# A change to a kernel

A Trainium2 kernel in raw Bass. Each change is traced through the code before it is run; then its result is given, and at the end why.

## The inputs

From the reference program:

~~~python
D_MODEL = 1024
BATCH = 1
SEQ = 256
DEPTH = 2
CHUNK = 64
Q_BLOCK = 128
HEAD_DIM = 64
FOX_HEADS = 8
FOX_DIM = FOX_HEADS * HEAD_DIM
GLA_HEADS = 4
GLA_DK = 64
GLA_DV = 128
GLA_QK = GLA_HEADS * GLA_DK
GLA_V = GLA_HEADS * GLA_DV
GLA_RANK = 16
GLA_TAU = 16.0
MIX_WIDTH = FOX_DIM + GLA_V
IN_COLS = 3 * FOX_DIM + FOX_HEADS + 2 * GLA_QK + 2 * GLA_V + GLA_RANK
S5_GROUP = 16
S5_GROUPS = D_MODEL // S5_GROUP
S5_STATE = 64
D_FF = 2816
N_EXPERTS = 8
TOP_K = 2
EXPERT_FF = 2816
N_EVEN = (DEPTH + 1) // 2
N_ODD = DEPTH // 2
EPS = 1e-6
N_MIXERS = 2
D_PLE = 256
RMS_EPS = 1e-6
SSD_EXPAND = 2
SSD_D_INNER = SSD_EXPAND * D_MODEL
SSD_HEAD_DIM = 64
SSD_HEADS = SSD_D_INNER // SSD_HEAD_DIM
SSD_GROUPS = 8
SSD_D_STATE = 128
SSD_CONV = 5
SSD_CHUNK = 128
SSD_BC = SSD_GROUPS * SSD_D_STATE
SSD_CONV_DIM = SSD_D_INNER + 4 * SSD_BC
SSD_IN_DIM = SSD_D_INNER + SSD_CONV_DIM + 2 * SSD_HEADS
GRID_W = 64
NA_HEAD_DIM = 64
NA_HEADS = D_MODEL // NA_HEAD_DIM
NA_WIN_ROWS = 8
def setup_inputs(seed=0):
    out = dict(first_inputs(seed))
    for name, value in second_inputs(seed + 1).items():
        if name != "x":
            out[name + "_2"] = value
    return out
def setup_inputs(seed=0):
    import zlib
    import numpy as np
    out = dict(_drawn_inputs(seed))
    spreads = {}
    factors = {'e_gla_b2': 8.0,
     'e_gla_norm': 3.807,
     'o_norm_mix': 6.099,
     'o_mod_mix_b': 3.305,
     'o_lam_re': 64.0,
     'o_log_dt': 2.887,
     'o_b_re': 3.283,
     'o_c_re': 2.778,
     'o_c_im': 3.23,
     'ffn1_norm_2': 4.876,
     'mix_norm_2': 2.843,
     'ffn2_norm_2': 7.508,
     'ple_norm_2': 58.613,
     'ple_post_norm_2': 44.857,
     'ssd_d_2': 64.0,
     'ssd_norm_2': 3.977,
     'na_q_norm_2': 28.363,
     'na_k_norm_2': 28.62,
     'na_rpb_2': 64.0,
     'ssd_conv_b_2': 5.815}
    for name, (base, spread) in spreads.items():
        noise = np.random.default_rng([zlib.crc32(name.encode()), seed]).standard_normal(out[name].shape)
        drawn = base * np.exp(spread * noise) if base else spread * noise
        out[name] = __import__('jax').numpy.asarray(drawn.astype(out[name].dtype))
    for name, factor in factors.items():
        out[name] = (out[name] * factor).astype(out[name].dtype)
    return out
~~~

## The kernel

This version passes the check below. Parts that the changes do not touch are left out, as marked.

~~~python
import math
from contextlib import ExitStack
import concourse.bass as bass
from concourse import mybir
F32 = mybir.dt.float32
F32R = mybir.dt.float32r
I32 = mybir.dt.int32
U32 = mybir.dt.uint32
ALU = mybir.AluOpType
ACT = mybir.ActivationFunctionType
P = 128
D = 1024
T = 256
FF = 2816
KD = D // P
KF = FF // P
COLS = 256
SETS = 3
# ... lines 19 to 23 left out
STAGE_UNITS = dict(
    mod_em=6, even_in=13, mod_om=6, s5_prep=0, even_out=2, even_ffn=15 + 3, s5_tab=0, s5_in=2, s5_glu=4, s5_out=3,
# ... lines 26 to 28 left out
class Unit:
    def __init__(self, c, v=0):
        self.c, self.v, self.r = c, v, c % SETS
    def at(self, d):
        return self.v * SETS + (self.c + d)
    def full(self):
        return self.v * 16 + 16 * (self.c // SETS + 1)
# ... lines 36 to 43 left out
def program(nc, A, out, stages=ORDER):
    base, n_units = {}, 0
    for name in stages:
        base[name] = n_units
# ... lines 48 to 51 left out
    def sb_both(name, shape):
        with nc.sbuf_tensor(name + "_r", shape, F32R) as rounded:
# ... lines 54 to 57 left out
    ring, ring_r = sb_both("ring", [P, 2 * SETS, 11 * COLS])
    xT = sb("xT", [P, KD, T])
    hT, hT_r = sb_both("hT", [P, KD, T])
    sq, sq_r = sb_both("sq", [P, KD, T])
# ... lines 62 to 80 left out
    ident = sb("ident", [P, P])
    ones = sb("ones", [P, T])
# ... lines 83 to 87 left out
    vrows = store_area[:, 72 * T:72 * T + 5 * P].rearrange("p (t q) -> p t q", q=P)
    vc = sb("vc", [P, 5, P])
    mods = sb("mods", [P, 4, 24])
    gains = sb("gains", [P, 4, KD])
    c_raw_cols = sb("c_raw_cols", [P, KD])
    csil = sb("csil", [P, KD])
    small = sb("small", [P, 128])
    banks = [ctx.enter_context(nc.psum_tensor(f"bank{i}", [P, 512], F32)) for i in range(8)]
    bank_sum, bank_x = banks[7], banks[6]
    slot_full = [sem(f"slot_full{i}") for i in range(2 * SETS)]
    unit_done = sem("unit_done")
    evac = sem("evac")
    silu_ready = sem("silu_ready")
    sq_ready, sum_ready, std_ready, h_ready = (sem(s) for s in ("sq_ready", "sum_ready", "std_ready", "h_ready"))
    x_ready = sem("x_ready")
    scaled = sem("scaled")
    const_ready = sem("const_ready")
    vec_in = sem("vec_in")
    x_in, c_in = sem("x_in"), sem("c_in")
    x_tr = sem("x_tr")
    vec_tr = sem("vec_tr")
# ... lines 109 to 111 left out
    mod_dve = sem("mod_dve")
# ... lines 113 to 162 left out
    where, vec_loads = {}, []
# ... lines 164 to 172 left out
    VEC_ROWS = (120, 77, 96, 120, 120)
# ... lines 174 to 199 left out
    def x_whole():
        head = {}
        at, now, nx, blocks = {}, (x_ready, 1), 1, KD - 2
        before = dict(even_in="em", even_ffn="ef", s5_in="om", moe="of", final="final", ffn1_0="ffn1_0", ssd_in="mix_0",
# ... lines 204 to 218 left out
    def slot(u, s, kk, rounded=False):
        return (ring_r if rounded else ring)[:, 2 * u.r + s, 0:kk * COLS].rearrange("p (k m) -> p k m", m=COLS)
    def repeat(eng, first, count, body, outer=0):
# ... lines 222 to 230 left out
    def area(first, n, width=T):
        return arena[:, first * T:(first + n) * T].rearrange("p (k t) -> p k t", t=width)
# ... lines 233 to 248 left out
    MIX_AT, EF_AT = (0, 1, 3, 5, 7, 9, 11), (2, 4, 6, 8, 10, 12)
# ... lines 250 to 296 left out
    HIGH, LOW = slice(0, P), slice(P, T)
# ... lines 298 to 317 left out
    dt_bank, pair_bank, turn_bank, cb_bank = banks[4], banks[4], banks[5], bank_sum
    def seg_parts(g, d, n):
        parts = []
        for j in range(2):
            hd, r = 2 * n + j, 32 * d + 4 * g + 2 * n + j
            seg = ssd_seg[g % 2][d][:, hd * 3 * P:(hd + 1) * 3 * P]
            row = (bank_x, turn_bank)[n][:, j * T:(j + 1) * T]
            if d == 0:
                parts += [(j, 0, seg[:, 0:T], row, r), (j, 1, seg[:, T:3 * P], row[:, P:T], r)]
            else:
                parts += [(j, 0, seg[:, 0:P], row[:, 0:P], r), (j, 1, seg[:, P:3 * P], row, r)]
        return parts
    ssd_seg = [[flat2(area(48, 6)), flat2(area(54, 6))], [flat2(area(63, 6)), flat2(area(69, 6))]]
    ssd_cb = [[t[:, 3 * P * d:3 * P * (d + 1)] for d in range(2)] for t in (std, rs)]
    ssd_x = [[flat2(sq[:, 4 * b + 2 * d:4 * b + 2 * d + 2, :]).rearrange("p (s f) -> p s f", s=2) for d in range(2)] for b in range(2)]
    run_rows, dt_rows = area(60, 1), area(61, 1)
    run_parts = store_area_r[:, 75 * T:76 * T]
    row_pick = store_area_r[:, 76 * T:76 * T + 64]
    run_cols = flat2(area(62, 1))[:, 0:P].rearrange("p (s r) -> p s r", s=2)
    dt_cols_t = flat2(area(62, 1))[:, P:2 * P].rearrange("p (s r) -> p s r", s=2)
# ... lines 338 to 340 left out
    na_q, na_k, na_v = area(0, 8), area(8, 8), area(16, 8, D)
    na_bias = flat2(area(24, 24)).rearrange("p (h r c) -> p h r c", h=16, c=64)
# ... lines 343 to 351 left out
    def gate_up_high(stage, u, s):
        last = (base[stage] + GU_UNITS - 1) % SETS
        return high_area(16 * ((u.r - last - 1) % SETS) + KD * s, KD)
    def down_high(i, s):
        return high_area(24 * (i % 2) + 11 * s, 11)
    WIDE = 2 * COLS
    DOWN_PARTS = ((0, 6), (6, 5))
    def gate_up_moe(u, k, rounded=True):
        return (ring_r if rounded else ring)[:, 2 * u.r:2 * u.r + 2, k * COLS:(k + 1) * COLS]
    def moe_set(n):
        return (base["moe"] + n) % SETS
    def high_place(u):
        return MOE_HIGH + (44, 22, 0)[(u.r - base["moe"]) % SETS]
    def gate_up_high_moe(u, s):
        return high_area(high_place(u) + KD * s, KD)
    def gate_up_high_pair(u, k):
        at = high_place(u) * T
        return store_area_r[:, at:at + 2 * KD * T].rearrange("p (s k m) -> p s k m", s=2, m=COLS)[:, :, k, :]
# ... lines 370 to 373 left out
    def gate_up_high_pair_256(i, k):
        at = high_place_256(i) * T
        return store_area_r[:, at:at + 2 * KD * T].rearrange("p (s k m) -> p s k m", s=2, m=COLS)[:, :, k, :]
# ... lines 377 to 380 left out
    def down_wide(u, rounded=False):
        return (ring_r if rounded else ring)[:, 2 * u.r:2 * u.r + 2, :].rearrange("p s f -> p (s f)").rearrange("p (j m) -> p j m", m=WIDE)
    def down_high_wide(i):
        at = (MOE_HIGH + 22 * (i % 2)) * T
        return store_area_r[:, at:at + 22 * T].rearrange("p (j m) -> p j m", m=WIDE)
    EVEN_SLOTS = 2 * GU_UNITS if has("even_ffn") else 0
    EVEN_H = KD if has("even_ffn") else 0
    def slots_before(stage, i):
        if stage == "moe":
            return i * 2 + EVEN_SLOTS
# ... lines 391 to 404 stand in the diff
        return [w[:, :, (n % 6) * 2 * COLS + s * COLS:(n % 6) * 2 * COLS + (s + 1) * COLS] for s in range(2)]
    def mod_weights(name):
        return A[name][0].rearrange("(p k) m -> p k m", p=P)
    def by_count(eng, expert):
        with eng.Fori(0, E_EXP) as e:
            n = eng.value_load(counts[0:1, bass.ds(e, 1)], min_val=0, max_val=T)
            with eng.If(n > P):
                expert(e, T)
            with eng.Else():
                expert(e, P)
    with nc.Block() as block:
# ... lines 416 to 429 stand in the diff
                sp.dma_start(d_rows[:, P:P + 2], A["ssd_d_2"].rearrange("a (j g) -> j (a g)", g=2)).then_inc(cols_in, 16)
                sp.dma_start(router[:, :, :], w3("o_router", 0)).then_inc(cols_in, 16)
                if has("s5_prep"):
                    for n, name in enumerate(("o_lam_re", "o_lam_im")):
                        sp.dma_start(prm(n), A[name][0].rearrange("(i g) q -> i (g q)", g=2)).then_inc(prm_in, 16)
                    sp.dma_start(prm(2, 2), A["o_log_dt"].rearrange("a (i g) -> i (a g)", g=2)).then_inc(prm_in, 16)
            def freed(u):
                if u.c >= SETS or not isinstance(u.v, int):
                    sp.wait_ge(unit_done, u.at(1 - SETS))
            def columns(stage, w, count=None, first=0):
                def body(u, i):
# ... lines 441 to 453 stand in the diff
                for s in range(2):
                    load(u, s, w[:, s * half:(s + 1) * half, i * COLS:(i + 1) * COLS])
            def rows_halved(first, w, count):
                for i in range(count):
                    rows_halved_unit(Unit(first + i), w, i)
            def modulation(u, n):
                freed(u)
                for s, w in enumerate(mod_columns(n)):
                    load(u, s, w)
            def s5_products(stage):
                w = w3(dict(s5_glu="o_w_glu", s5_out="o_w_o")[stage], 0)
                for st, at, kind, i in S5_UNITS:
                    if st == stage and kind == "mod":
                        modulation(Unit(base[stage] + at), i)
                    if st == stage and kind != "mod":
                        u = Unit(base[stage] + at)
                        freed(u)
                        for s in range(2):
                            load(u, s, w[:, :, (2 * i + s) * COLS:(2 * i + s + 1) * COLS])
            def even_ffn():
                for at, (kind, i) in enumerate(EF_UNITS):
                    u = Unit(base["even_ffn"] + at)
                    if kind == "gate":
                        freed(u)
                        for s, name in enumerate(("e_ffn_gate", "e_ffn_up")):
                            load(u, s, w3(name, 0)[:, :, i * COLS:(i + 1) * COLS])
# ... lines 480 to 483 left out
            def ffn(stage, w_gate, w_up, w_down):
                def body(u, i):
                    freed(u)
                    for s, w in enumerate((w_gate, w_up)):
                        load(u, s, w[:, :, bass.ds(i * COLS, COLS)])
                repeat(sp, base[stage], GU_UNITS, body)
# ... lines 490 to 493 left out
            def even_in():
                w, mod = w3("e_w_in", 0), mod_weights("e_mod_ffn_w")
                for at in range(STAGE_UNITS["even_in"]):
                    u = Unit(base["even_in"] + at)
                    freed(u)
                    if at in MIX_AT:
                        c0, n0, c1, n1 = EVEN[MIX_AT.index(at)]
                        load(u, 0, w[:, :, c0:c0 + n0])
                        load(u, 1, w[:, :, c1:c1 + n1])
                    else:
                        col = EF_AT.index(at) * 2 * COLS
                        for s in range(2):
# ... lines 506 to 512 stand in the diff
                    columns(stage, w3("e_w_o", 0))
                if stage == "even_ffn":
                    even_ffn()
                if stage == "mod_om":
                    for n in range(6):
# ... lines 518 to 520 left out
                if stage == "s5_in":
                    columns(stage, w3("o_w_in", 0))
                    sp.wait_ge(*X_AT["om"])
                    for n, name in enumerate(("o_b_re", "o_b_im")):
                        sp.dma_start(b_raw[n], A[name][0].rearrange("(i g) q k -> (g q) i k", g=2)).then_inc(raw_in, 16)
                    for n, name in enumerate(("o_c_re", "o_c_im")):
                        sp.dma_start(c_raw[n], A[name][0].rearrange("(m g) k q -> (g k) m q", g=8)).then_inc(raw_in, 16)
                if stage == "moe":
                    first = base[stage]
                    kinds = [A[n][0].rearrange("e (k p) m -> e p k m", p=P) for n in ("o_exp_gate", "o_exp_up", "o_exp_down")]
                    with sp.Fori(0, E_EXP) as e:
                        def expert_columns(n, col, rows=slice(0, KF)):
                            return kinds[n][bass.ds(e, 1), :, rows, col].rearrange("a p k m -> p (a k) m")
                        def body(u, i):
                            freed(u)
                            for s in range(2):
                                load(u, s, expert_columns(s, bass.ds(i * COLS, COLS), slice(0, KD)))
                        repeat(sp, first, GU_UNITS, body, outer=e * 5)
                        for i in range(DN_UNITS):
                            u = Unit(first + GU_UNITS + i, e * 5)
                            freed(u)
                            sp.sem_inc(down_freed, 1)
                            c, half = divmod(i, 2)
                            for s, (j, n) in enumerate(DOWN_PARTS):
                                sp.dma_start(down_wide(u)[:, j:j + n, :],
                                             expert_columns(2, slice(c * WIDE, (c + 1) * WIDE),
                                                            slice(11 * half + j, 11 * half + j + n))).then_inc(slot_full[2 * u.r + s], 16)
                if stage == "ssd_in":
                    w = w3("ssd_w_in_2", 0)
                    u = Unit(base[stage])
                    freed(u)
                    for s in range(2):
                        load(u, s, w[:, :, 8192 + NH * s:8192 + NH * (s + 1)])
                    for i, (kind, *tiles) in enumerate(SSD_UNITS):
                        u = Unit(base[stage] + 1 + i)
                        freed(u)
                        for s, tile in enumerate(tiles):
                            col = (2048 if kind == "conv" else 0) + tile * P
                            load(u, s, w[:, :, col:col + COLS])
                if stage == "ssd_out":
                    rows_halved(base[stage], w3("ssd_w_out_2", 0), 4)
                if stage == "na_in":
                    columns(stage, w3("na_w_qkv_2", 0))
                if stage == "na_out":
                    columns(stage, w3("na_w_out_2", 0))
                if stage[:5] in ("ffn1_", "ffn2_"):
                    ffn2(stage, stage[:4], int(stage[5]))
                if stage[:4] == "ple_":
                    columns(stage, w3("ple_w_proj_2", int(stage[4])), 2)
                    columns(stage, w3("ple_w_gate_2", int(stage[4])), 2, first=2)
            sp.wait_ge(cols_in, 16 * (len(COL_LOADS) + 3))
            if has("moe"):
                sp.wait_ge(down_freed, E_EXP * DN_UNITS)
            sp.wait_ge(out_cp, 4)
            sp.dma_start(out[0].rearrange("(a p) d -> p a d", p=P),
                         sq[:, :, :].rearrange("p k t -> p (k t)").rearrange("p (a d) -> p a d", a=2)).then_inc(out_done, 16)
            sp.wait_ge(out_done, 16)
        @block.gpsimd
        def _(pool):
# ... lines 580 to 586 left out
            fill(ident[:, :], 0.0)
            fill(ones[:, :], 1.0)
# ... lines 589 to 618 left out
            def s5_angles():
                pool.wait_ge(s5_cols, 1)
                for c in range(NS // 2):
# ... lines 622 to 626 left out
                    tally.up(nc.gpsimd.tensor_scalar(k, r2, MAGIC, None, ALU.add))
# ... lines 628 to 631 left out
            def s5_main():
# ... lines 633 to 635 left out
                for i in range(NS + 1):
                    if i < NS:
                        pool.wait_ge(bu_turned, i + 1)
                        t = s5_t[i % 2]
                        nc.gpsimd.tensor_tensor(t[:, 0, 0, :], t[:, 0, 0, :], t[:, 1, 1, :], ALU.add)
# ... lines 641 to 677 left out
        def _(pe):
            mm = nc.tensor.matmul
            pe.wait_ge(const_ready, 1)
            pe.wait_ge(x_in, 16)
            x_tok = sq[:, :, :].rearrange("p k t -> p (k t)").rearrange("p (a d) -> p a d", a=2)
            for b in range(4):
                for j in range(2):
                    k = 2 * b + j
                    for a in range(2):
# ... lines 687 to 698 stand in the diff
            def wide(u, kk, rhs, ready=None):
                banks_free(u)
                for s in range(2):
                    pe.wait_ge(slot_full[2 * u.r + s], u.full())
                    w = slot(u, s, kk)
                    for t in range(2):
# ... lines 705 to 710 left out
            def tokens_first(u, kk, lhs, width=COLS):
                banks_free(u)
                for s in range(2):
                    pe.wait_ge(slot_full[2 * u.r + s], u.full())
                    for a in range(2):
                        for k in range(kk):
                            i = mm(banks[2 * u.r + s][:, a * COLS:(a + 1) * COLS], lhs(k, a), slot(u, s, kk)[:, k, :],
                                   start=(k == 0), stop=(k == kk - 1))
                i.then_inc(unit_done, 1)
            def deep(u, kk, rhs, ready=None):
                banks_free(u)
                for s in range(2):
                    pe.wait_ge(slot_full[2 * u.r + s], u.full())
                for t in range(2):
                    for k in range(kk):
# ... lines 726 to 728 left out
                        i = mm(banks[2 * u.r][:, t * T:(t + 1) * T], slot(u, s, kk // 2)[:, j, t * P:(t + 1) * P], rhs(k),
                               start=(k == 0), stop=(k == kk - 1))
                i.then_inc(unit_done, 1)
            def norm(name):
                n = NORMS[name][0]
                for k in range(KD):
                    if k in (0, X_HEAD[name]):
                        pe.wait_ge(sq_ready, 2 * n + 1 + (k > 0))
                    i = mm(bank_sum[:, 0:T], ones[:, 0:P], sq[:, k, :], start=(k == 0), stop=(k == KD - 1))
# ... lines 738 to 741 left out
            def h(k):
                return hT[:, k, :]
            def mod_sums(u, parts, bank):
                for s in range(2):
                    for t in range(2):
                        i = mm(bank[:, 2 * s + t:2 * s + t + 1], parts[:, s, t * P:(t + 1) * P], ones[:, 0:1],
# ... lines 748 to 759 stand in the diff
                for s in range(2):
                    for t in range(2):
                        col = 4 * i + 2 * s + t
# ... lines 763 to 769 stand in the diff
                banks_free(u)
                pe.wait_ge(mod_dve, mod_count(n + 1))
                mod_sums(u, ring[:, 2 * u.r:2 * u.r + 2, 0:COLS], banks[2 * u.r])
            def even_ffn():
                norm("ef")
                first = base["even_ffn"]
                def gate_up(u, i):
                    banks_free(u)
                    for s in range(2):
                        high, low = even_high(s), slot(u, s, KD, rounded=True)
# ... lines 780 to 805 left out
            def ffn(stage, name):
# ... lines 807 to 820 left out
                def gate_up(u, i):
                    banks_free(u)
                    for s in range(2):
                        pe.wait_ge(w_low, slots_before(stage, i) + (s + 1))
                        high, low = gate_up_high(stage, u, s), slot(u, s, KD, rounded=True)
# ... lines 826 to 838 left out
                def down(i):
                    u = Unit(first + GU_UNITS + i)
                    banks_free(u)
                    pe.wait_ge(w_low, slots_before(stage, GU_UNITS + i) + 2)
                    for t in range(2):
                        cols = slice(t * P, (t + 1) * P)
                        w_hi = lambda k: down_high(i, k // 11)[:, k % 11, cols]
                        w_lo = lambda k: slot(u, k // 11, 11, rounded=True)[:, k % 11, cols]
# ... lines 847 to 900 left out
            def even_mixer():
# ... lines 902 to 906 left out
                for s, n in ((0, 8), (1, 16)):
                    pe.wait_ge(slot_full[2 * u.r + s], u.full())
# ... lines 909 to 1003 left out
            def moe():
# ... lines 1005 to 1027 left out
                mm(bank_sum[:, 16:24], ones[:, 0:P], chosen[1], start=False, stop=True).then_inc(pos_ready, 1)
# ... lines 1029 to 1144 left out
                def expert(e, n):
# ... lines 1146 to 1151 left out
                    for j in range(4):
# ... lines 1153 to 1156 left out
                        for t in range(2):
                            for a in range(2):
                                k = 2 * j + t
                                dst = (fetched_256 if n > P else fetched)[j][:, t * n:(t + 1) * n]
# ... lines 1161 to 1173 left out
            def ssd():
# ... lines 1175 to 1179 left out
                for s in range(2):
                    pe.wait_ge(slot_full[2 * u.r + s], u.full())
# ... lines 1182 to 1187 left out
                def quarter(t):
# ... lines 1189 to 1192 left out
                    if half == 0:
                        pe.wait_ge(slot_full[2 * u.r + s], u.full())
# ... lines 1195 to 1199 left out
                def columns():
                    pe.wait_ge(dt_ready, 1)
                    for n, rows in enumerate((run_rows, dt_rows)):
                        for s in range(2):
                            nc.tensor.transpose(bank_x[:, n * P + s * 64:n * P + s * 64 + 64], rows[0:64, 0, s * P:(s + 1) * P],
                                                ident[0:64, 0:64])
                    nc.tensor.transpose(bank_x[:, T:T + 16], d_rows[:, 0:P], ident[0:16, 0:16]).then_inc(dt_tr, 1)
# ... lines 1207 to 1320 left out
            def ple(stage):
                i = int(stage[4])
                pe.wait_ge(p_in, 16 * (i + 1))
                for f in range(2):
                    for a in range(2):
                        ins = nc.tensor.transpose(bank_x[:, f * T + a * P:f * T + (a + 1) * P],
                                                  p_tok[:, a, f * P:(f + 1) * P], ident[:, :])
# ... lines 1328 to 1335 left out
                for k in range(KD):
                    ins = mm(bank_sum[:, 0:T], ones[:, 0:P], sq[:, k, :], start=(k == 0), stop=(k == KD - 1))
                ins.then_inc(post_sum, 1)
                wide(Unit(base[stage] + 3), KD, h)
            for stage in stages:
                if stage == "mod_em":
                    mod_em()
                if stage == "even_in":
# ... lines 1344 to 1374 left out
            for b in range(4):
                a, half = divmod(b, 2)
                for j in range(4):
                    k = 4 * half + j
                    i = nc.tensor.transpose(banks[b][:, j * P:(j + 1) * P], xT[:, k, a * P:(a + 1) * P], ident[:, :])
                i.then_inc(out_tr, 1)
        @block.scalar
# ... lines 1382 to 1393 stand in the diff
                updates, value = X_AT[name]
                head = X_HEAD[name]
                if updates is not x_ready:
                    value -= 1
                se.wait_ge(updates, value)
                activation(sq[:, 0:head, :], xT[:, 0:head, :], ACT.Square).then_inc(sq_ready, 1)
                se.wait_ge(*X_AT[name])
                activation(sq[:, head:, :], xT[:, head:, :], ACT.Square).then_inc(sq_ready, 1)
# ... lines 1402 to 1404 left out
                activation(std[:, 0:T], bank_sum[:, 0:T], ACT.Sqrt, bias=small[:, 0:1], scale=1.0 / D).then_inc(std_ready, 1)
# ... lines 1406 to 1426 left out
            def high_part(u, s, kk, dst):
                se.wait_ge(slot_full[2 * u.r + s], u.full())
                activation(dst, slot(u, s, kk), ACT.Copy).then_inc(w_high, 1)
            def ffn(stage, name):
# ... lines 1431 to 1444 left out
                def step(u, i):
                    if u.c == first + GU_UNITS - 1:
                        down(0)
                    else:
                        se.wait_ge(unit_done, u.at(2 - SETS))
# ... lines 1450 to 1462 left out
            def silu(u):
                se.wait_ge(unit_done, u.at(1))
                if u.c >= SETS or not isinstance(u.v, int):
                    se.wait_ge(evac, u.at(1 - SETS))
                activation(silu_g[:, u.r, :], banks[2 * u.r][:, :], ACT.Silu).then_inc(silu_ready, 1)
            def store(stage, i, dst, func=ACT.Copy, scale=1.0, with_ef=0):
                u = Unit(base[stage] + i)
                se.wait_ge(unit_done, u.at(1))
                for s in range(2):
                    ins = activation(dst(s), banks[2 * u.r + s][:, :], func, scale=scale)
# ... lines 1473 to 1475 left out
            def by_half(v, s):
                return v[:, :, s * COLS:(s + 1) * COLS]
# ... lines 1478 to 1484 left out
            def softplus_of_minus_abs(x, p):
# ... lines 1486 to 1489 left out
                activation(x[1], x[1], ACT.Ln, bias=ones[0:p, 0:1]).then_inc(soft_ready, 1)
# ... lines 1491 to 1515 left out
            def even_mixer():
# ... lines 1517 to 1537 left out
                activation(soft[:, 0:2, :], soft[:, 0:2, :], ACT.Ln, bias=ones[:, 0:1]).then_inc(soft_ready, 1)
# ... lines 1539 to 1602 left out
            def moe():
# ... lines 1604 to 1612 left out
                def expert(e, n):
# ... lines 1614 to 1621 left out
                    for j in range(4):
                        se.wait_ge(gathered, e * 4 + (j + 1))
                        last = bank_sum if n > P else banks[2 * moe_set(0) + 1]
                        src = (banks[2 * moe_set(0)], banks[2 * moe_set(2)], banks[2 * moe_set(1)], last)[j][:, 0:2 * n]
                        activation(xg_r[:, 2 * j:2 * j + 2, 0:n], src.rearrange("p (k t) -> p k t", k=2),
                                   ACT.Copy).then_inc(gather_cp, 1)
                    def silu_units(u, i):
                        se.wait_ge(unit_done, u.at(1))
                        se.wait_ge(evac, u.at(1 - SETS))
# ... lines 1631 to 1633 left out
                    def step(u, i):
                        if isinstance(i, int) and i == GU_UNITS - 1:
                            down_high_parts(0, e)
                        else:
                            se.wait_ge(unit_done, u.at(0 if isinstance(i, int) and i == 0 else 2 - SETS))
# ... lines 1639 to 1682 left out
                def down_high_parts(i, e):
                    u = Unit(first + GU_UNITS + i, e * 5)
                    se.wait_ge(unit_done, u.at(-1))
                    for s, (j, m) in enumerate(DOWN_PARTS):
                        se.wait_ge(slot_full[2 * u.r + s], u.full())
                        activation(down_high_wide(i)[:, j:j + m, :], down_wide(u)[:, j:j + m, :], ACT.Copy).then_inc(w_high, 1)
                def hidden_high(u, i, e):
                    se.wait_ge(hid_turned, e * GU_UNITS + (i + 1))
                    dst = act_r[:, 2 * i:2 * i + 2, HIGH] if isinstance(i, int) else act_r[:, bass.ds(i * 2, 2), HIGH]
                    activation(dst, banks[2 * u.r + 1][:, 0:T].rearrange("p (k t) -> p k t", k=2), ACT.Copy).then_inc(hid_high, 1)
                by_count(se, expert)
            def ssd():
# ... lines 1695 to 1709 left out
                activation(run_rows[0:64, 0, :], run_rows[0:64, 0, :], ACT.Ln, bias=ones[0:64, 0:1]).then_inc(dt_soft, 1)
# ... lines 1711 to 1753 left out
                for half in range(2):
# ... lines 1755 to 1757 left out
                    activation(flat((sq, hT)[half][:, :, :]), arena[:, 8 * half * T:8 * (half + 1) * T], ACT.Square).then_inc(y_sq, 1)
                se.wait_ge(y_sum, 1)
                activation(std[:, 0:T], bank_sum[:, 0:T], ACT.Sqrt, bias=small[:, 0:1], scale=1.0 / 2048).then_inc(y_std, 1)
            def load_biases():
                for half, low in ((0, -2), (1, -3)):
                    for i in range(6):
                        src = bass.AP(tensor=A["na_rpb_2"].tensor, offset=(low + i + 7) * 31 + 15 - 63,
                                      ap=[[1, 64], [15 * 31, 16], [1, 64]])
                        nc.scalar.dma_start(na_bias[64 * half:64 * half + 64, :, i, :], src).then_inc(rpb_in, 16)
            def na():
# ... lines 1768 to 1776 left out
                for c in range(4):
                    u = Unit(first + c)
                    dst = (na_q, na_k)[c // 2]
# ... lines 1780 to 1782 left out
                    for s in range(2):
                        activation(flat(sq[:, 4 * (c % 2) + 2 * s:4 * (c % 2) + 2 * s + 2, :]), banks[2 * u.r + s][:, :], ACT.Square)\
                            .then_inc(qk_raw, 1)
                    nc.scalar.activation(flat(dst[:, 4 * (c % 2):4 * (c % 2) + 2, :]), banks[2 * u.r][:, :], ACT.Copy).then_inc(qk_sq, 1)
                    activation(flat(dst[:, 4 * (c % 2) + 2:4 * (c % 2) + 4, :]), banks[2 * u.r + 1][:, :], ACT.Copy).then_inc(evac, 1)
# ... lines 1788 to 1793 left out
            def ple(stage):
                i = int(stage[4])
                nc.scalar.dma_start(p_tok, A["p_2"][i, 0].rearrange("(a p) m -> p a m", p=P)).then_inc(p_in, 16)
                def turned():
                    se.wait_ge(p_tr, i + 1)
                    activation(flat(pT), bank_x[:, :], ACT.Copy).then_inc(p_cp, 1)
# ... lines 1800 to 1803 left out
                activation(sq[:, :, :], act[:, 8:16, :], ACT.Square).then_inc(post_sq, 1)
# ... lines 1805 to 1811 left out
                activation(std[:, 0:T], bank_sum[:, 0:T], ACT.Sqrt, bias=small[:, 0:1], scale=1.0 / D).then_inc(post_std, 1)
                gate(1)
            for stage in stages:
                if stage == "even_in":
# ... lines 1816 to 1839 left out
        def _(ve):
            tally = Tally(v_chain)
            def input_in():
                for b in range(4):
                    ve.wait_ge(x_tr, b + 1)
                    i = nc.vector.tensor_copy(xT[:, 2 * b:2 * b + 2, :], banks[b][:, :].rearrange("p (k t) -> p k t", t=T))
                i.then_inc(x_ready, 1)
            def vectors_in():
# ... lines 1848 to 1854 stand in the diff
            def norm(name):
                n, gain, shift = NORMS[name]
                ve.wait_ge(std_ready, n + 1)
                r = std[:, T:2 * T] if name == "ef" else rs[:, 0:T]
                tally.up(nc.vector.reciprocal(r, std[:, 0:T]))
                tally.wait(ve)
                for k in range(KD):
                    ins = nc.vector.scalar_tensor_tensor(
                        out=(xT if name == "final" else hT)[:, k, :], in0=xT[:, k, :], scalar=gain(k), in1=r,
                        op0=ALU.mult, op1=ALU.mult)
                    if name != "final":
# ... lines 1866 to 1884 stand in the diff
                    if k == 0:
                        for s in range(2):
                            ve.wait_ge(slot_full[2 * u.r + s], u.full())
                        nc.vector.tensor_scalar(w(0), w(0), csil[:, 0:1], None, ALU.mult).then_inc(mod_dve, 1)
                    else:
                        ve.wait_ge(mod_dve, before + k)
                        nc.vector.scalar_tensor_tensor(out=w(0), in0=w(k), scalar=csil[:, k:k + 1], in1=w(0),
                                                       op0=ALU.mult, op1=ALU.add).then_inc(mod_dve, 1)
            def mod_om(n, rows=range(KD)):
                products_in_place(Unit(base["mod_om"] + n), mod_count(n), rows)
            def even_low(i, s):
                low_part(Unit(base["even_ffn"] + i), s, KD, even_high(s), 2 * i)
            def mod_out(u, m, i, bank):
                ve.wait_ge(unit_done, u.at(1))
                col = i * 4
                dst, bias = ((mods[:, m, col:col + 4], vc[:, 2, 24 * m + col:24 * m + col + 4]) if isinstance(i, int) else
                             (mods[:, m, bass.ds(col, 4)], vc[:, 2, bass.ds(col + 24 * m, 4)]))
                nc.vector.tensor_tensor(dst, bank[:, 0:4], bias, ALU.add).then_inc(evac, 1)
            def mod_gain(m, last):
                name = ("e_norm_mix", "e_norm_ffn", "o_norm_mix", "o_norm_ffn")[m]
                if last is not None:
                    ve.wait_ge(evac, last + 1)
                nc.vector.scalar_tensor_tensor(out=gains[:, m, :], in0=mods[:, m, KD:2 * KD], scalar=1.0,
# ... lines 1908 to 1923 stand in the diff
                shift = NORMS["ef"][2]
                def step(u, i):
                    if i + 1 < GU_UNITS:
                        even_low(i + 1, 0)
                    ve.wait_ge(silu_ready, silus[0] + i + 1)
                    gate_times_up(u, i)
# ... lines 1930 to 1932 left out
                for k in range(KD):
                    ve.wait_ge(h_high, k + 1)
                    nc.vector.scalar_tensor_tensor(out=h_lo[:, k, :], in0=hT[:, k, :], scalar=shift(k), in1=as_f(h_hi[:, k, :]),
                                                   op0=ALU.add, op1=ALU.subtract).then_inc(h_low, 1)
                for at, (kind, i) in enumerate(EF_UNITS):
                    u = Unit(first + at)
                    if kind != "mod" and at + 1 < len(EF_UNITS) and EF_UNITS[at + 1][0] == "mod":
                        products_in_place(Unit(first + at + 1), mod_count(EF_UNITS[at + 1][1]))
                    if kind == "gate":
                        step(u, i)
                    if kind == "mod":
                        mod_out(u, 2 + i // 6, i % 6, banks[2 * u.r])
                    if kind == "down":
                        ve.wait_ge(unit_done, u.at(1))
                        add_to_x(u, i, lambda k: mods[:, 1, 16 + k:17 + k])
                silus[0] += GU_UNITS
            def add_to_x(u, i, gate):
                x = xT[:, 2 * i:2 * i + 2, :].rearrange("p k t -> p (k t)")
                if not callable(gate):
                    nc.vector.scalar_tensor_tensor(out=x, in0=banks[u.r * 2][:, :], scalar=gate, in1=x,
                                                   op0=ALU.mult, op1=ALU.add).then_inc(evac, 1)
                    return
                for t in range(2):
                    xt = xT[:, 2 * i + t, :]
                    ins = nc.vector.scalar_tensor_tensor(out=xt, in0=banks[u.r * 2][:, t * T:(t + 1) * T],
                                                         scalar=gate(2 * i + t), in1=xt, op0=ALU.mult, op1=ALU.add)
# ... lines 1959 to 1962 left out
            def low_part(u, s, kk, high, before):
                ve.wait_ge(w_high, before + (s + 1))
                nc.vector.tensor_tensor(slot(u, s, kk, rounded=True), slot(u, s, kk), as_f(high), ALU.subtract).then_inc(w_low, 1)
# ... lines 1966 to 2005 left out
            def attention(at):
                def maxima(h):
# ... lines 2008 to 2011 left out
                    for a in range(2):
                        tally.up(nc.vector.tensor_tensor_reduce(
                            out=like(probs[:, h % PROBS, at.span(a)], at.mask(h, a)), in0=like(banks[h % 2][:, at.span(a)], at.mask(h, a)),
                            in1=at.mask(h, a), scale=1.0,
                            scalar=-3e38, op0=ALU.add, op1=ALU.max, accum_out=row_max[:, h % 2, a:a + 1]))
# ... lines 2017 to 2028 left out
                        maxima(step)
                    if at is FOX and step < at.heads:
                        half = KD // 2 * (step % 2)
                        mod_om(2 + step // 2, range(half, half + KD // 2))
                    if step >= 1:
                        divide(step - 1)
# ... lines 2035 to 2041 stand in the diff
                tally.up(nc.vector.tensor_scalar(x, x, 0.0, None, ALU.min))
                tally.wait(ve)
                tally.up(nc.vector.tensor_tensor(x, x, gate_low[0:8, 0, :], ALU.subtract))
                tally.wait(ve)
                tally.up(nc.vector.tensor_tensor_scan(fox_cum[0:8, 0, :], ones[0:8, :], x, 0.0, ALU.mult, ALU.subtract))
# ... lines 2047 to 2053 left out
                for j in range(2):
                    tally.up(nc.vector.tensor_tensor_scan(gla_b[:, j, :], ones[:, :], gate_in[:, j, :], 0.0, ALU.mult, ALU.add))
# ... lines 2056 to 2086 left out
                ve.wait_ge(unit_done, base["even_in"] + STAGE_UNITS["even_in"])
                tally.up(nc.vector.tensor_tensor(mods[:, 1, :], bank_sum[:, 0:24], vc[:, 2, 24:48], ALU.add))
# ... lines 2089 to 2110 left out
                nc.vector.tensor_tensor(mods[:, 2, :], bank_sum[:, 0:24], vc[:, 2, 48:72], ALU.add).then_inc(evac, STAGE_UNITS["mod_om"])
# ... lines 2112 to 2160 left out
            def s5_in():
# ... lines 2162 to 2189 left out
                for i in range(NS + 3):
# ... lines 2191 to 2211 left out
                    if i >= 6 and (i - 6) % 4 == 0:
                        m = (i - 6) // 4
                        ve.wait_ge(w_used, 4 * m + 4)
                        nc.vector.scalar_tensor_tensor(out=act[:, 8 + m, :], in0=act[:, m, :], scalar=vcol("o_d_skip", m),
                                                       in1=banks[3 + m % 3][:, 0:T], op0=ALU.mult, op1=ALU.add).then_inc(y_read, 1)
# ... lines 2217 to 2229 left out
            def moe():
# ... lines 2231 to 2268 left out
                vec.tensor_tensor(rt(POS), bank_sum[:, 0:16].rearrange("p (a e) -> p a e", a=2), rt(CHOSEN), ALU.mult).then_inc(scatter_read, 1)
# ... lines 2270 to 2300 left out
                def units_128(e):
                    for j in range(4):
                        ve.wait_ge(gather_cp, e * 4 + (j + 1))
                        src = banks[(2 * moe_set(0), 2 * moe_set(2), 2 * moe_set(1), 2 * moe_set(0) + 1)[j]][:, 0:T]
# ... lines 2305 to 2330 left out
                def units_256(e):
                    for j in range(4):
                        ve.wait_ge(gather_cp, e * 4 + (j + 1))
                        src = (banks[2 * moe_set(0)], banks[2 * moe_set(2)], banks[2 * moe_set(1)], bank_sum)[j][:, :]
# ... lines 2335 to 2366 left out
            def ssd():
# ... lines 2368 to 2391 left out
                def taps(i, part):
                    if part == 0:
                        ve.wait_ge(evac, first + 1 + i + 1)
                    for n in range(5 * part, 5 * part + 5):
# ... lines 2396 to 2399 left out
                        out, src = arena[:, j * T:(j + 1) * T], conv_buf[:, t, tap:tap + T]
# ... lines 2401 to 2409 left out
                def columns():
                    ve.wait_ge(dt_tr, 1)
                    tally.up(vec.tensor_copy(dt_cols_t, bank_x[:, P:2 * P].rearrange("p (s r) -> p s r", s=2)))
                    tally.up(vec.tensor_copy(run_cols, bank_x[:, 0:P].rearrange("p (s r) -> p s r", s=2)))
                    tally.wait(ve)
                    vec.tensor_copy(d_cols, bank_x[:, T:T + 16]).then_inc(dt_cols, 1)
                    ve.wait_ge(dt_cols, 1)
                def read_pairs(g):
                    ve.wait_ge(pair_ready, 2 * g + 2)
                    for n in range(2):
                        k = 2 * g + n
                        x = arena[:, k * T:(k + 1) * T]
                        vec.scalar_tensor_tensor(out=x, in0=x, scalar=d_cols[:, k:k + 1], in1=pair_bank[:, n * T:(n + 1) * T],
                                                 op0=ALU.mult, op1=ALU.add).then_inc(pair_read, 1)
# ... lines 2424 to 2499 left out
            def ple(stage):
# ... lines 2501 to 2520 left out
                ins.then_inc(x_ready, 1)
# ... lines 2522 to 2582 left out
~~~

## The check

Each version is built for the chip and then run in the instruction-level simulator with its race detector on. The run must end, and the outputs must be finite and agree with the reference within bounds. A version can fail by a data race, a semaphore race, a deadlock, NaN or inf, wrong values, a read of memory that it has not written, or a refusal by the build. The simulator fills memory that was never written with NaN and refuses most reads of bytes that still belong to an earlier tile.

## Change 1, to the kernel above

~~~diff
--- before.py
+++ after.py
@@ -391,14 +391,14 @@
         return (i + (SPLIT.index(stage) * STAGE_UNITS[stage] + (STAGE_UNITS["moe"] if has("moe") else 0))) * 2 + EVEN_SLOTS
     def next_unit(u):
         return Unit(u.c + 1, u.v)
-    MOD_STEPS = 2 * KD
-    em_parts = lambda i: area(2 * i, 2)
+    def em_weights(u, k):
+        return ring[:, 2 * u.r + k // 4, (k % 4) * 2 * COLS:(k % 4 + 1) * 2 * COLS]
     EF_UNITS = [("gate", n) for n in range(GU_UNITS)]
     EF_UNITS += [("down", 0), ("mod", 6), ("down", 1), ("mod", 7), ("down", 2), ("mod", 8), ("down", 3)]
     S5_UNITS = [("s5_glu", 0, "glu", 0), ("s5_glu", 1, "mod", 9), ("s5_glu", 2, "glu", 1), ("s5_glu", 3, "mod", 10),
                 ("s5_out", 0, "out", 0), ("s5_out", 1, "mod", 11), ("s5_out", 2, "out", 1)]
     OM_SUMS = (0, 1, 3, 5, 7, 9)
-    mod_count = lambda n: 6 * MOD_STEPS + KD * (6 + n)
+    mod_count = lambda n: KD * (12 + n)
     even_high = lambda s: high_area(64 + KD * s, KD)
     def mod_columns(n):
         w = mod_weights(("o_mod_mix_w", "o_mod_ffn_w")[n // 6])
@@ -416,14 +416,10 @@
         @block.sync
         def _(sp):
             sp.dma_start(c_raw_cols[:, :], A["c"].rearrange("a (p k) -> p (a k)", p=P)).then_inc(c_in, 16)
-            sp.dma_start(sq[:, :, :].rearrange("p k t -> p (k t)").rearrange("p (a d) -> p a d", a=2),
-                         A["x"][0].rearrange("(a p) d -> p a d", p=P)).then_inc(x_in, 16)
             def load(u, s, src):
                 kk, m = src.shape[1], src.shape[2]
                 sp.dma_start(slot(u, s, kk)[:, :, 0:m], src).then_inc(slot_full[2 * u.r + s], 16)
             def small_loads():
-                for dst, src in vec_loads[::2]:
-                  sp.dma_start(dst, src).then_inc(vec_in, 16)
                 for dst, src in COL_LOADS:
                   sp.dma_start(dst, src).then_inc(cols_in, 16)
                 sp.dma_start(gla_w2[:, :], A["e_gla_w2"][0]).then_inc(cols_in, 16)
@@ -441,13 +437,19 @@
                     freed(u)
                     for s in range(2):
                         load(u, s, w[:, :, bass.ds(i * (2 * COLS) + s * COLS, COLS)])
-                if stage == "mod_em":
-                    for i in range(6):
-                        if i == SETS:
-                            small_loads()
-                        body(Unit(i), i)
-                    return
                 repeat(sp, base[stage] + first, count or STAGE_UNITS[stage], body)
+            def mod_em():
+                w = mod_weights("e_mod_mix_w")
+                for i in range(6):
+                    u = Unit(base["mod_em"] + i)
+                    freed(u)
+                    for s in range(2):
+                        sp.dma_start(ring[:, 2 * u.r + s, 0:8 * COLS].rearrange("p (k m) -> p k m", m=2 * COLS),
+                                     w[:, 4 * s:4 * s + 4, i * 2 * COLS:(i + 1) * 2 * COLS]).then_inc(slot_full[2 * u.r + s], 16)
+                    if i == 0:
+                        sp.dma_start(sq[:, :, :].rearrange("p k t -> p (k t)").rearrange("p (a d) -> p a d", a=2),
+                                     A["x"][0].rearrange("(a p) d -> p a d", p=P)).then_inc(x_in, 16)
+                small_loads()
             def rows_halved_unit(u, w, i):
                 half = w.shape[1] // 2
                 freed(u)
@@ -506,7 +508,7 @@
                             load(u, s, mod[:, :, col + s * COLS:col + (s + 1) * COLS])
             for stage in stages:
                 if stage == "mod_em":
-                    columns(stage, mod_weights("e_mod_mix_w"))
+                    mod_em()
                 if stage == "even_in":
                     even_in()
                 if stage == "even_out":
@@ -687,12 +689,13 @@
                         i = nc.tensor.transpose(banks[b][:, j * T + a * P:j * T + (a + 1) * P],
                                                 x_tok[:, a, k * P:(k + 1) * P], ident[:, :])
                 i.then_inc(x_tr, 1)
-            pe.wait_ge(vec_in, 16 * len(vec_loads))
-            for t in range(5):
-                n = VEC_ROWS[t]
-                i = nc.tensor.transpose((bank_x if t < 4 else bank_sum)[:, (t % 4) * P:(t % 4) * P + n],
-                                        vrows[0:n, t, :], ident[0:n, 0:n])
-            i.then_inc(vec_tr, 1)
+            def vectors():
+                pe.wait_ge(vec_in, 16 * len(vec_loads))
+                for t in range(5):
+                    n = VEC_ROWS[t]
+                    i = nc.tensor.transpose((bank_x if t < 4 else banks[5])[:, (t % 4) * P:(t % 4) * P + n],
+                                            vrows[0:n, t, :], ident[0:n, 0:n])
+                i.then_inc(vec_tr, 1)
             def banks_free(u):
                 if u.c >= SETS or not isinstance(u.v, int):
                     pe.wait_ge(evac, u.at(1 - SETS))
@@ -748,12 +751,15 @@
                                start=True, stop=True)
                 i.then_inc(unit_done, 1)
             def mod_em():
-                pe.wait_ge(x_ready, 1)
                 for i in range(6):
                     u = Unit(base["mod_em"] + i)
-                    banks_free(u)
-                    pe.wait_ge(mod_dve, MOD_STEPS * (i + 1))
-                    mod_sums(u, em_parts(i), banks[2 * u.r])
+                    pe.wait_ge(mod_dve, KD * (i + 1))
+                    for t in range(4):
+                        ins = mm(banks[4][:, 4 * i + t:4 * i + t + 1], em_weights(u, 0)[:, t * P:(t + 1) * P], ones[:, 0:1],
+                                 start=True, stop=True)
+                    ins.then_inc(unit_done, 1)
+                    if i == 2:
+                        vectors()
             def mod_in_attention(u, i, count):
                 pe.wait_ge(mod_dve, count)
                 w = ring[:, 2 * u.r:2 * u.r + 2, 0:COLS]
@@ -763,7 +769,7 @@
                         ins = mm(bank_sum[:, col:col + 1], w[:, s, t * P:(t + 1) * P], ones[:, 0:1], start=True, stop=True)
                 ins.then_inc(unit_done, 1)
             def mod_ef(i):
-                mod_in_attention(Unit(base["even_in"] + EF_AT[i]), i, 6 * MOD_STEPS + KD * (i + 1))
+                mod_in_attention(Unit(base["even_in"] + EF_AT[i]), i, KD * (6 + i + 1))
             def mod_om(n):
                 mod_in_attention(Unit(base["mod_om"] + n), n, mod_count(n + 1))
             def modulation(u, n):
@@ -1382,12 +1388,9 @@
         def _(se):
             activation = nc.scalar.activation
             tally = Tally(a_chain)
-            loads = vec_loads[1::2]
-            for dst, src in loads[:6]:
-                nc.scalar.dma_start(dst, src).then_inc(vec_in, 16)
             se.wait_ge(c_in, 16)
             activation(csil[:, :], c_raw_cols[:, :], ACT.Silu).then_inc(csil_ready, 1)
-            for dst, src in loads[6:]:
+            for dst, src in vec_loads:
                 nc.scalar.dma_start(dst, src).then_inc(vec_in, 16)
             def norm(name, meanwhile=None):
                 n, _, shift = NORMS[name]
@@ -1848,7 +1851,7 @@
                 ve.wait_ge(vec_tr, 1)
                 for t in range(5):
                     n = VEC_ROWS[t]
-                    i = nc.vector.tensor_copy(vc[:, t, 0:n], (bank_x if t < 4 else bank_sum)[:, (t % 4) * P:(t % 4) * P + n])
+                    i = nc.vector.tensor_copy(vc[:, t, 0:n], (bank_x if t < 4 else banks[5])[:, (t % 4) * P:(t % 4) * P + n])
                 i.then_inc(vec_ready, 1)
                 ve.wait_ge(vec_ready, 1)
             silus = [0]
@@ -1866,19 +1869,6 @@
                         ins.then_inc(scaled if shift else h_ready, 1)
                 if name == "final":
                     ins.then_inc(x_ready, 1)
-            def mod_products(u, parts, before):
-                for s in range(2):
-                    ve.wait_ge(slot_full[2 * u.r + s], u.full())
-                for k in range(KD):
-                    for s in range(2):
-                        w, c = slot(u, s, KD)[:, k, :], csil[:, k:k + 1]
-                        if k == 0:
-                            ins = nc.vector.tensor_scalar(parts[:, s, :], w, c, None, ALU.mult)
-                        else:
-                            ve.wait_ge(mod_dve, before + (2 * (k - 1) + s + 1))
-                            ins = nc.vector.scalar_tensor_tensor(out=parts[:, s, :], in0=w, scalar=c, in1=parts[:, s, :],
-                                                                 op0=ALU.mult, op1=ALU.add)
-                        ins.then_inc(mod_dve, 1)
             def products_in_place(u, before, rows=range(KD)):
                 w = lambda k: ring[:, 2 * u.r:2 * u.r + 2, k * COLS:(k + 1) * COLS]
                 for k in rows:
@@ -1908,16 +1898,25 @@
                                                in1=vcol(name, 0, KD), op0=ALU.add, op1=ALU.mult).then_inc(mod_ready, 1)
             def mod_em():
                 ve.wait_ge(csil_ready, 1)
-                for i in range(7):
-                    if i < 6:
-                        mod_products(Unit(base["mod_em"] + i), em_parts(i), MOD_STEPS * i)
+                for i in range(6):
+                    u = Unit(base["mod_em"] + i)
+                    for k in range(KD):
+                        if k % 4 == 0:
+                            ve.wait_ge(slot_full[2 * u.r + k // 4], u.full())
+                        w, c = em_weights(u, k), csil[:, k:k + 1]
+                        if k == 0:
+                            ins = nc.vector.tensor_scalar(w, w, c, None, ALU.mult)
+                        else:
+                            ve.wait_ge(mod_dve, KD * i + k)
+                            ins = nc.vector.scalar_tensor_tensor(out=em_weights(u, 0), in0=w, scalar=c, in1=em_weights(u, 0),
+                                                                 op0=ALU.mult, op1=ALU.add)
+                        ins.then_inc(mod_dve, 1)
                     if i == 0:
                         input_in()
-                    if i == 1:
+                    if i == 3:
                         vectors_in()
-                    if i >= 1:
-                        u = Unit(base["mod_em"] + i - 1)
-                        mod_out(u, 0, i - 1, banks[2 * u.r])
+                ve.wait_ge(unit_done, base["mod_em"] + 6)
+                nc.vector.tensor_tensor(mods[:, 0, :], banks[4][:, 0:24], vc[:, 2, 0:24], ALU.add).then_inc(evac, 6)
                 mod_gain(0, base["mod_em"] + 5)
             def even_ffn():
                 first = base["even_ffn"]
@@ -2035,7 +2034,7 @@
             def even_mixer():
                 norm("em")
                 def products(i):
-                    products_in_place(Unit(base["even_in"] + EF_AT[i]), 6 * MOD_STEPS + KD * i)
+                    products_in_place(Unit(base["even_in"] + EF_AT[i]), KD * (6 + i))
                 products(0)
                 ve.wait_ge(soft_ready, 1)
                 x = gate_in[0:8, 2, :]
~~~

### Trace

1. Hunks in diff order.
- `MOD_STEPS` and `em_parts` go. `em_weights(u, k)` views `ring` as 512-wide rows, and `mod_count` becomes `KD * (12 + n)`.
- Sync: the `x` load leaves the start, and half of `vec_loads` leaves `small_loads()`. A new `mod_em` loads 4 rows of 512 per slot, then `x` into `sq` after unit 0. `small_loads()` now comes after unit 5.
- PE: `vectors()` runs after unit 2, with its fifth transpose in `banks[5]`. Sums go to `banks[4]` columns 0..23, with no `x_ready` wait and no `banks_free`. `mod_ef` gets a new count.
- ACT: all of `vec_loads` is issued after the Silu.
- DVE: `vectors_in` reads `banks[5]`. `mod_products` goes, products are formed in place in `ring`, and one add covers 24 columns with `evac` +6. `products(i)` gets a new count.

2. Shapes. A slot holds 11*256 = 2816 floats and a load fills 8*256 = 2048, as 4 rows of 512. For k=3, `em_weights` gives slot 0, 1536:2048. For k=4 it gives slot 1, 0:512, and for k=7 slot 1, 1536:2048. The source is `w[:, 4*s:4*s+4, i*512:(i+1)*512]`, so slot s holds k = 4s..4s+3, which matches `k // 4` and `k % 4`. The last unit takes 2560:3072, the end of 6*512. `csil` comes from `(p k)` and the weights from `(p k) m`, so the k of the scalar is the k of the row.

3. Is the order of output columns kept? The old column was `4*i + 2*s + t` with 256 columns per s and 128 per t, which is source column 512i + 256s + 128t. The new `4 * i + t` takes 512i + 128t for t in 0..3. These are the same 24 columns. The old bias for m=0 was `vc[:, 2, col:col+4]`, and the new one is `vc[:, 2, 0:24]`. They are equal.

4. Ring reuse. Units 0..2 need no wait. Unit 3 has r=0, and `freed` waits `unit_done >= 3+1-3 = 1`. PE gives that after `mod_dve >= 8` and its four matmuls on row 0. The eighth DVE product is the one that reads k=7 in slot 1, so both slots are finished. Unit 5 waits for 3. The first even_in unit, c=6, waits for 4, which is unit 3 of the same ring set. `full()` is 16 for units 0..2 and 32 for 3..5, with one DMA per slot per unit, so two DMAs never share a count in flight.

5. DVE chain. At unit i, k=0 waits slot 0 and scales row 0 in place. k=1 waits `mod_dve >= 8i+1`, and k=7 waits 8i+7. Each reads the accumulator only after the previous product has completed, which the Trainium skill requires even on one engine. Slot 1 is waited at k=4, before its first read. Row 0 of the next unit lies in another ring set and needs no product of the previous one. Input and output are the same addresses in the scaling, and both tensor operands of the later steps cover the same partitions. `tensor_scalar` here could use two ports, but an exact in-place pattern lets neither port overwrite an element that the other still has to read.

6. Counts. After six units `mod_dve` is 48. `products(0)` passes 8*6 = 48, and its k=1 waits 49. `mod_ef(0)` waits 8*7 = 56, and `mod_ef(5)` waits 96. `mod_count(0)` is 96. The old values were 96, 104, 144 and 144, so each shifts by exactly 48. `modulation` and `mod_om` on PE take `mod_count(n+1)`, and the DVE side takes `mod_count(n)`. These stay consistent.

7. Could the new order deadlock? PE first waits `const_ready`, then `x_in`. Sync issues `x` after unit 0's loads, and unit 0 has no wait. DVE finishes unit 0 (8), then `input_in` waits `x_tr` 1..4, which PE issues before `mod_em`. PE unit 0 needs 8, unit 1 needs 16, unit 2 needs 24. PE then waits `vec_in`, whose DMAs ACT issues after only `c_in`. DVE at unit 3 needs the ring load, gated by `unit_done >= 1`, then waits `vec_tr`, which PE gives before it asks for 32. DVE units 4 and 5 need `unit_done` 2 and 3, both given before `vectors()`. The chain closes with `ve.wait_ge(unit_done, base["mod_em"] + 6)`. `small_loads` comes after the wait for 3, and nothing in the printed startup path waits `cols_in`.

8. PSUM. Input transposes use banks 0..3, the sums bank 4, and the vectors banks 6 and 5. While DVE copies banks 0..3, PE may be writing bank 4, which is another bank. Vectors are copied after `vec_tr`, while PE may run unit 3 in bank 4 only. The add reads bank 4 after `unit_done` 6. Each sum column is a single matmul with `start=True, stop=True`, so clearing `has_written` bits over the whole bank, which the Trainium skill's page on PSUM describes, loses no partial sum and leaves data alone. All 24 columns are written before the read.

9. The removed `x_ready` wait: may PE overwrite banks 0..3 before `input_in` reads them? Its new sums never touch them. For c=6, `banks_free` waits `evac >= 4`, met only by the +6 add, which follows `input_in` on DVE. In addition, `norm` on PE needs `sq_ready`, which ACT gives after `x_ready`. ACT's squares overwrite `sq` only after `x_tr` and then `x_ready`, so PE's reads of the staged input are over.

10. `evac` goes 0 to 6 in one step. Waits for 1..5 were those of the removed em `banks_free`. Could another engine's `evac` increment meet `mod_gain`'s wait for 6? The projections that ACT evacuates use `hT`, which DVE writes in `norm("em")` from `gains`, after `mod_gain`. A wait of 5 or 6 for bank 5 or 4 reuse therefore also follows the reads, and bank 5 was drained before `vec_ready`, which DVE awaits. A larger compute increment already appears in the `mod_om` add.

11. First writers. `vrows` is filled by ACT's DMAs, all counted by `16 * len(vec_loads)`. `vc` is complete after `ve.wait_ge(vec_ready, 1)` at i=3, before the final add. `csil` is covered by `csil_ready`, and `ones` by `const_ready` as PE's other sums use it; the pool lines that raise it are left out. The add has one PSUM and one SBUF tensor input, both fp32, which is legal. `em_parts` no longer writes the arena, and no printed line still uses either removed name. Left-out lines might, but are stated untouched.

12. Weighing: no fault was found. The riskiest new access is PE reading row 0 of a unit in place in `ring` while sync wants to refill that set. `pe.wait_ge(mod_dve, KD * (i + 1))` with `freed(u)` closes it. Next is the reuse of banks 4 and 5 in even_in, closed by the single `evac` +6 after the add. What stays open is left-out code that might lean on the earlier `small_loads` or on bank timing. The forecast is that the version passes.

Verdict before the run: it passes the check (chance of passing: 88 in 100).

### Result

The version passed the check. It also gave the right result on a Trainium2 chip.

## Why change 1 passed

A near version failed with a data race:

~~~text
PsumBankConflict: PSUM bank conflict (core 0): DVE READ(bank7) and the earlier PE WRITE(bank7) both use PSUM bank 7, partitions 0-31, and nothing orders them: the earlier instruction is PE instruction #53 and engine DVE is only synchronized with PE instructions through #45.
Prior Instruction I-1306 :  PE Matmult out=[dt.float32@bank7_set:[[512, 128], [1, 256]]] in=[dt.float32@sq_set+1792:[[2048, 128], [1, 256]], dt.float32@ones_set:[[256, 128], [1, 128]]] start_tensor_calc=False stop_tensor_calc=True tile_size=(128, 128) tile_position=(0, 0)  update:S[sum_ready]++1
[cut]
~~~

From that version to this one:

~~~diff
--- before.py
+++ after.py
@@ -756,5 +756,5 @@
                     pe.wait_ge(mod_dve, KD * (i + 1))
                     for t in range(4):
-                        ins = mm(bank_sum[:, 4 * i + t:4 * i + t + 1], em_weights(u, 0)[:, t * P:(t + 1) * P], ones[:, 0:1],
+                        ins = mm(banks[4][:, 4 * i + t:4 * i + t + 1], em_weights(u, 0)[:, t * P:(t + 1) * P], ones[:, 0:1],
                                  start=True, stop=True)
                     ins.then_inc(unit_done, 1)
@@ -1917,5 +1917,5 @@
                         vectors_in()
                 ve.wait_ge(unit_done, base["mod_em"] + 6)
-                nc.vector.tensor_tensor(mods[:, 0, :], bank_sum[:, 0:24], vc[:, 2, 0:24], ALU.add).then_inc(evac, 6)
+                nc.vector.tensor_tensor(mods[:, 0, :], banks[4][:, 0:24], vc[:, 2, 0:24], ALU.add).then_inc(evac, 6)
                 mod_gain(0, base["mod_em"] + 5)
             def even_ffn():
~~~

The riskiest place is the PSUM bank of the em sums. PE does not wait for DVE's add: after its six units it goes on to `norm("em")`, whose matmuls write `bank_sum[:, 0:T]` and wait only for `sq_ready`. ACT can give that once `x_ready` stands, long before the add. `unit_done` orders PE's sums before DVE's read, but nothing orders the read before the norm.

The near version kept the sums in `bank_sum`, and its message shows this pair. PE issues 16 input transposes, 5 vector transposes and 24 sum matmuls, so `unit_done` 6 covers 45 instructions. The eighth norm matmul is #53: it reads `sq_set+1792`, has stop True and updates `sum_ready`. The DVE read is then the add over `bank_sum[:, 0:24]`. Other columns would not help: the skill page on PSUM counts a collision by bank and quadrant.

`banks[4]` removes the overlap. The norm stays in bank 7. The first even_in unit with r=2 is c=8, but it is `mod_ef(0)`, which writes `bank_sum` and calls no `banks_free`. The next one with r=2 is c=11, for which `banks_free` asks `evac >= 9`, a count that includes the add's `.then_inc(evac, 6)`. Its matmuls are in left-out lines. In the old per-unit form `mod_out` read `banks[2 * u.r]`, also away from bank 7.

The trace in hindsight. The forecast was right. Step 12's reuse point, closed by the single `evac` +6, is only one half; the bank of the sums is what the near version had wrong. Steps 8 to 10 never set the add against `norm("em")` writing `bank_sum`, so the reason for choosing bank 4 is missing.

Step 10 is false twice. "Waits for 1..5 were those of the removed em banks_free": em units 3, 4 and 5 waited for 1, 2 and 3. "A wait of 5 or 6 for bank 5 or 4 reuse": the wait for 5 is c=7, banks 2 and 3; a wait for 6 would be c=8, but that unit is `mod_ef(0)`, which writes `bank_sum` without `banks_free`, so banks 4 and 5 come with c=11 and a wait for 9.

Step 12 left open the left-out code around `small_loads` and bank timing; the pass settles that for the simulator, and the chip run gave the right result. Step 7 spoke only for printed lines there.

To carry over. When PSUM results of several units are gathered in one bank and read once at the end, list what the writing engine issues next without waiting for that read, and check that none of it uses the same bank, whatever the columns.
